# A change to a kernel

A Trainium2 kernel in raw Bass. Each change is traced through the code before it is run; then its result is given, and at the end why.

## The inputs

From the reference program:

~~~python
D_MODEL = 1024
BATCH = 1
SEQ = 512
DEPTH = 1
DEC_BATCH = 8
DEC_SEQ = 4
PAST_LEN = 256
PAGE_SIZE = 128
HEAD_DIM = 64
H_A = 6
H_B = 6
C_GROUPS = 4
C_GROUP_DIM = 64
W_A = H_A * HEAD_DIM
W_B = H_B * HEAD_DIM
W_C = C_GROUPS * C_GROUP_DIM
MIX_WIDTH = W_A + W_B + W_C
IN_WIDTH = 3 * W_A + 3 * W_B + 2 * W_C
MOBA_BLOCK = 256
MOBA_TOPK = 3
MOBA_QBLOCK = 64
SB_QBLOCK = 128
CHUNK = 128
D_FF = 4 * D_MODEL
DEEPNORM_ALPHA = (2 * DEPTH) ** 0.25
DEEPNORM_BETA = (8 * DEPTH) ** -0.25
LN_EPS = 1e-5
kernel_name = 'hymba_moba_stickbreak_gmlp_deepnorm_step'
_drawn_inputs = setup_inputs
def setup_inputs(seed: int = 0) -> dict:
    key = jax.random.key(seed)
    ks = jax.random.split(key, 24)
    n_pages = PAST_LEN // PAGE_SIZE
    n_used = DEC_BATCH * n_pages
    n_pool = n_used + n_used // 4
    f32 = jnp.float32
    nrm = lambda k, shape, s: jax.random.normal(k, shape, f32) * s
    cshape = (DEPTH, n_pool, PAGE_SIZE, H_A, HEAD_DIM)
    cshape_b = (DEPTH, n_pool, PAGE_SIZE, H_B, HEAD_DIM)
    page_table = jax.random.permutation(ks[6], n_pool)[:n_used].astype(jnp.int32).reshape(DEC_BATCH, n_pages)
    w_in = nrm(ks[7], (DEPTH, D_MODEL, IN_WIDTH), D_MODEL ** -0.5)
    col = jnp.arange(IN_WIDTH)
    is_value = ((col >= 2 * W_A) & (col < 3 * W_A)) | ((col >= 3 * W_A + 2 * W_B) & (col < 3 * W_A + 3 * W_B))
    w_in = w_in * jnp.where(is_value, DEEPNORM_BETA, 1.0).astype(f32)
    return {
        'x_prompt': nrm(ks[0], (BATCH, SEQ, D_MODEL), 1.0),
        'x_sample': nrm(ks[1], (DEC_BATCH, DEC_SEQ, D_MODEL), 1.0),
        'cache_k_a': nrm(ks[2], cshape, 1.0),
        'cache_v_a': nrm(ks[3], cshape, 1.0),
        'cache_k_b': nrm(ks[4], cshape_b, 1.0),
        'cache_v_b': nrm(ks[5], cshape_b, 1.0),
        'page_table': page_table,
        'ln_in_g': 1.0 + nrm(ks[8], (D_MODEL,), 0.02),
        'ln_in_b': nrm(ks[9], (D_MODEL,), 0.02),
        'w_in': w_in,
        'w_out': nrm(ks[10], (DEPTH, MIX_WIDTH, D_MODEL), MIX_WIDTH ** -0.5 * DEEPNORM_BETA),
        'w_spatial': nrm(ks[11], (DEPTH, C_GROUPS, CHUNK, CHUNK), CHUNK ** -0.5),
        'b_spatial': 1.0 + nrm(ks[12], (DEPTH, C_GROUPS, CHUNK), 0.1),
        'ln_c_g': 1.0 + nrm(ks[13], (DEPTH, C_GROUPS, C_GROUP_DIM), 0.02),
        'ln_c_b': nrm(ks[14], (DEPTH, C_GROUPS, C_GROUP_DIM), 0.02),
        'ln1_g': 1.0 + nrm(ks[15], (DEPTH, D_MODEL), 0.02),
        'ln1_b': nrm(ks[16], (DEPTH, D_MODEL), 0.02),
        'w_ff1': nrm(ks[17], (DEPTH, D_MODEL, D_FF), D_MODEL ** -0.5 * DEEPNORM_BETA),
        'w_ff2': nrm(ks[18], (DEPTH, D_FF, D_MODEL), D_FF ** -0.5 * DEEPNORM_BETA),
        'ln2_g': 1.0 + nrm(ks[19], (DEPTH, D_MODEL), 0.02),
        'ln2_b': nrm(ks[20], (DEPTH, D_MODEL), 0.02),
    }
def setup_inputs(seed=0):
    import zlib
    import numpy as np
    out = dict(_drawn_inputs(seed))
    spreads = {}
    factors = {'b_spatial': 2.86,
     'ln_c_b': 2.917,
     'ln1_g': 7.824,
     'ln1_b': 7.8,
     'ln2_g': 8.055,
     'ln2_b': 8.361}
    for name, (base, spread) in spreads.items():
        noise = np.random.default_rng([zlib.crc32(name.encode()), seed]).standard_normal(out[name].shape)
        drawn = base * np.exp(spread * noise) if base else spread * noise
        out[name] = __import__('jax').numpy.asarray(drawn.astype(out[name].dtype))
    for name, factor in factors.items():
        out[name] = (out[name] * factor).astype(out[name].dtype)
    return out
~~~

## The kernel

This version passes the check below. Parts that the changes do not touch are left out, as marked.

~~~python
from contextlib import ExitStack
import numpy as np
from concourse import mybir
ALU = mybir.AluOpType
ACT = mybir.ActivationFunctionType
AX_X = mybir.AxisListType.X
F32 = mybir.dt.float32
F32R = mybir.dt.float32r
I32 = mybir.dt.int32
P = 128
D_MODEL = 1024
KT = D_MODEL // P
SEQ = 512
NB = 8
NQ = 4
NS = NB * NQ
T = SEQ + NS
QT = SEQ // P
CUT = NS + 2 * P
WIDE = (T - CUT, CUT)
SAMPLES, PROMPT = slice(0, NS), slice(NS, T)
HD = 64
H = 6
PAIRS = H // 2
W_ATT = H * HD
GROUPS = 4
W_C = GROUPS * HD
# ... lines 28 to 30 left out
CHUNK = 128
# ... lines 32 to 40 left out
SK = PAST + NS
IN_UNITS = 22
OUT_UNITS = D_MODEL // P
FG = 4
# ... lines 45 to 47 left out
STAGE = 2
RING = 4
# ... lines 50 to 55 left out
X_ORDER = (QT, *range(QT))
C_TILE = (2, 3, 0, 1)
Y_ORDER = (0, 1, QT, 2, 3)
def tile_cols(t):
    return SAMPLES if t == QT else slice(NS + P * t, NS + P * (t + 1))
def _pack(*sizes):
    at, out = 0, {}
    for name, cols in sizes:
# ... lines 64 to 66 left out
CONST, CONSTS = _pack(("ident", P), ("below_neg", P), ("upto", P), ("mean", P))
# ... lines 68 to 70 left out
def hybrid_layer(nc, x_prompt, x_sample, weights, cache_k_a, cache_v_a, cache_k_b, cache_v_b,
# ... lines 72 to 83 left out
    rows = [P] * QT + [NS]
    with ExitStack() as ctx:
        def sb(name, shape, dt=F32, to=None):
            return (to or ctx).enter_context(nc.sbuf_tensor(name, shape, dt))
        def sem(name):
            return ctx.enter_context(nc.semaphore(name))
        cst = sb("cst", [P, CONSTS])
        h_hi = sb("h_hi", [P, KT, T], F32R)
        h_lo = sb("h_lo", [P, KT, T], F32R)
        m_hi = sb("m_hi", [P, KT, T], F32R)
        m_lo = sb("m_lo", [P, KT, T], F32R)
        w_raw = sb("w_raw", [P, STAGE, KT * P])
        w_hi = sb("w_hi", [P, RING, KT * P], F32R)
        w_lo = sb("w_lo", [P, RING, KT * P], F32R)
        lnp = sb("lnp", [P, 4, KT])
        eps = sb("eps", [P, 1])
        warm = sb("warm", [P, 1])
        qbd = [sb(f"qbd{y}", [P, NB, PAIRS, 32]) for y in range(2)]
# ... lines 102 to 114 left out
        xin = sb("xin", [P, QT + 1, D_MODEL], to=ph)
        x_n = sb("x_n", [P, KT, T], to=ph)
        dist = sb("dist", [P, SEQ], to=ph)
        x_st = sb("x_st", [P, QT + 1, 12], to=ph)
        x_mv = sb("x_mv", [P, QT + 1, 2], to=ph)
        x_sd = sb("x_sd", [P, QT + 1], to=ph)
        x_rs = sb("x_rs", [P, QT + 1], to=ph)
        x_sh = sb("x_sh", [P, QT + 1], to=ph)
# ... lines 123 to 139 left out
        left = sb("left", [P, 2, SEQ], to=pr)
# ... lines 141 to 144 left out
        q_st = sb("q_st", [P, 2, 2, SEQ], F32R, to=pr)
# ... lines 146 to 153 left out
        wbd = sb("wbd", [NS, GROUPS, NS], to=sa)
# ... lines 155 to 177 left out
        wo_hi = sb("wo_hi", [P, OUT_UNITS - RING, KT * P], F32R, to=wo)
        wo_lo = sb("wo_lo", [P, OUT_UNITS - RING, KT * P], F32R, to=wo)
        wo.close()
        ln2 = sb("ln2", [P, 2, D_MODEL], to=ff)
        y_n = sb("y_n", [P, QT + 1, D_MODEL], to=ff)
# ... lines 183 to 188 left out
        acc = ctx.enter_context(nc.psum_tensor("acc", [P, 4, 512], F32))
        s_bank = [ctx.enter_context(nc.psum_tensor(f"s_bank{j}", [P, 512], F32)) for j in range(2)]
        t_bank = ctx.enter_context(nc.psum_tensor("t_bank", [P, 512], F32))
        o_bank = ctx.enter_context(nc.psum_tensor("o_bank", [P, 512], F32))
        def c_(name, r=P, lo=0, hi=None):
            where, t = (CONST, cst) if name in CONST else (S_CONST, s_cst)
            at, n = where[name]
            if t is s_cst and at < S_ROWS:
                t = s_rows
            elif t is s_cst:
                at -= S_ROWS
            return t[0:r, at + lo:at + (n if hi is None else hi)]
        def ident(r):
            return c_("ident", r, 0, r)
        x_loaded = [sem(f"x_loaded{j}") for j in range(QT + 1)]
        const_loaded, const2_loaded, s_const_loaded = sem("const_loaded"), sem("const2_loaded"), sem("s_const_loaded")
        pages_loaded = sem("pages_loaded")
        x_stat = sem("x_stat")
        x_std = sem("x_std")
# ... lines 208 to 216 stand in the diff
        hi_done, lo_done = sem("hi_done"), sem("lo_done")
        half_done = sem("half_done")
        acc_act, acc_dve = sem("acc_act"), sem("acc_dve")
        z_copied, q_copied = sem("z_copied"), sem("q_copied")
        q_stack_hi, q_stack_lo = sem("q_stack_hi"), sem("q_stack_lo")
        k_stack_hi, k_stack_lo = sem("k_stack_hi"), sem("k_stack_lo")
# ... lines 223 to 270 left out
        y_std = sem("y_std")
        y_rec = sem("y_rec")
        y_copied = sem("y_copied")
        y_pool_scaled, y_pool_done = sem("y_pool_scaled"), sem("y_pool_done")
        y_centred, y_dve_done = sem("y_centred"), sem("y_dve_done")
# ... lines 276 to 284 stand in the diff
            i, s = divmod(n, 8)
            return i, s, s // 2, s % 2, P * (s // 2 + 1)
        OWN = (slice(0, HD), slice(HD, P))
        Q_PARTS = (slice(0, 2 * P), slice(2 * P, SEQ))
        def k_st(i):
            return (m_hi, m_lo)[i % 2][:, 6:8, PROMPT]
        def pt_bank(n):
            return t_bank[:, :] if n % 2 == 0 else acc[:, 2, :]
        def y_banks(o):
            return ((s_bank[0][:, :], s_bank[1][:, :]), (t_bank[:, :], o_bank[:, :]),
                    (acc[:, 2, :], acc[:, 3, :]))[o % 3]
        def last_bank(q):
            return acc[:, q % (4 if q < KT else 2), 0:WIDE[1 - q // KT]]
        TURNS = [(0, 0), (0, 1), (1, 0), (1, 1), (2, 0), (2, 1), (3, 0), (4, 0), (3, 1), (4, 1)]
        def turned(o, j):
            return TURNS.index((o, j)) + 1
# ... lines 301 to 303 left out
        def keys_sem(n):
            return kp_loaded[K_SLOT[n]], 16 * PAGES * (K_SLOT[:n].count(K_SLOT[n]) + 1)
        def values_of(gi, b4, pg):
            if (gi, b4) in V_IN_KEYS:
                return keys_of(V_IN_KEYS[gi, b4])[:, pg].rearrange("p c k -> p (c k)")
            if gi == 1:
                return w_raw[:, b4, W_ATT * pg:W_ATT * (pg + 1)]
# ... lines 311 to 313 left out
        def halves(hf):
            return (slice(CUT, T), slice(0, CUT))[hf]
# ... lines 316 to 326 left out
        OUT_ORDER = [(0, m) for m in range(RING)] + [(1, 0)] + [(0, m) for m in range(RING, KT)] \
# ... lines 328 to 345 left out
        def _(sp):
            at, n = CONST["ident"]
            for t in X_ORDER[:2]:
                sp.dma_start(x_rows_sb(t), x_rows[t]).then_inc(x_loaded[t], 16)
            sp.dma_start(cst[:, at:at + n], consts[:, at:at + n]).then_inc(const_loaded, 16)
            sp.dma_start(lnp[:, :, :], ln_cols).then_inc(const_loaded, 16)
            for t in X_ORDER[2:]:
# ... lines 353 to 385 left out
            for u in range(IN_UNITS + 1, IN_UNITS + RING):
# ... lines 387 to 402 left out
            sp.wait_ge(lo_done, IN_UNITS + RING)
# ... lines 404 to 424 left out
            for u in range(IN_UNITS + RING, FF0):
                load_first(u)
            def segment(kind, par, prev, c):
                for j in range(FG):
                    load_unit(c["unit"] + j, (FF0 + j) % STAGE, c["unit"] + (j - STAGE + 1))
            mlp(sp, segment)
            for j, row in enumerate((ln2_g, ln2_b)):
                sp.dma_start(ln2[:, j, :], row.to_broadcast([P, D_MODEL])).then_inc(ln2_loaded, 16)
            def store(o, j, done, count):
                t = Y_ORDER[o]
                dst = y_prompt[0, P * t:P * (t + 1), :] if t < QT else y_sample.rearrange("b t d -> (b t) d")
                sp.wait_ge(done, count)
                sp.dma_start(dst[:, 512 * j:512 * (j + 1)],
                             y_n[0:rows[t], o, 512 * j:512 * (j + 1)]).then_inc(y_written, 16)
# ... lines 439 to 444 left out
            store(4, 1, y_dve_done, 4)
            sp.wait_ge(y_written, 16 * 2 * (QT + 1))
            for j in range(2):
                sp.wait_ge(kv_out[j], 16 * 6)
            sp.wait_ge(samples_written, 16 * 5)
# ... lines 450 to 456 stand in the diff
                                            w_hi[:, slot, part].bitcast(F32), ALU.subtract)
                op.then_inc(lo_done, 1)
# ... lines 459 to 471 stand in the diff
            for h in range(H):
                pool.tensor_scalar(sid_r[:, h, :], c_("ident"), SLOPES[h], None, ALU.mult).then_inc(bias_ready, 1)
            lo_part(3, 3 % STAGE, 3)
            pool.tensor_copy(id_r[:, :], c_("ident")).then_inc(bias_ready, 1)
            pool.tensor_copy(below_r[:, :], c_("below_neg")).then_inc(bias_ready, 1)
            def keep_samples(i):
                y, p = divmod(i, PAIRS)
                if i == 0:
                    pool.wait_ge(zeroed, 3)
                pool.wait_ge(acc_act, 3 * i + 3)
                pool.wait_ge(acc_dve, 3 * i + 3)
                for h in range(2):
                    r = slice(HD * h, HD * (h + 1))
                    pool.tensor_copy(qbd[y][r, :, p, 8 * p + NQ * h:8 * p + NQ * (h + 1)],
                                     z_q[i % 2][r, SAMPLES].rearrange("d (b q) -> d b q", q=NQ)).then_inc(q_copied, 1)
                    pool.wait_ge(q_copied, 2 * i + h + 1)
                pool.tensor_copy(k_new[y][:, p, :], z_kv[i % 2][:, 0, SAMPLES]).then_inc(z_copied, 1)
            for u in range(4, IN_UNITS + RING):
                lo_part(u % RING, u % STAGE, u)
                if u in (10, 12):
                    pool.wait_ge(s_const_loaded, 32)
                    a = 2 * ((u - 10) // 2)
                    src = c_("s_bias" if a == 0 else "s_neg")
                    pool.tensor_copy(sb_r[:, a:a + 2, :], src.rearrange("p (g k) -> p g k", k=SK)).then_inc(sb_ready, 1)
                if u >= 7 and (u - 7) % 3 == 0 and (u - 7) // 3 < 6:
                    pool.wait_ge(lo_done, u + 1)
# ... lines 498 to 501 left out
            for j, row in enumerate((lnc_g, lnc_b)):
# ... lines 503 to 508 left out
            pool.wait_ge(wbd_zero, 1)
            for b in range(NB):
                pool.dma_start(wbd[NQ * b:NQ * (b + 1), :, NQ * b:NQ * (b + 1)],
                               w_spatial[0:NQ, :, 0:NQ]).then_inc(g_loaded, 16)
            pool.wait_ge(g_loaded, 16 * (3 + GROUPS + NB))
            for g in range(GROUPS):
# ... lines 515 to 521 stand in the diff
                                            wo_hi[:, u - IN_UNITS - RING, part].bitcast(F32), ALU.subtract)
                op.then_inc(lo_done, 1)
            for u in range(FF0, FF0 + RING):
                lo_part(u % RING, u % STAGE, u)
            pool.wait_ge(mean_copied, 2)
            for k in range(DVE_CENTRES, KT):
                pool.tensor_tensor(res[:, k, halves(1)], res[:, k, halves(1)], mean_b[:, halves(1)],
                                   ALU.subtract).then_inc(centred_pool, 1)
            pool.wait_ge(norm1_lo, 2 * KT)
            for k in range(KT):
                pool.tensor_scalar(res[:, k, :], res[:, k, :], lnp[:, 3, k:k + 1], ALPHA, ALU.add,
                                   ALU.mult).then_inc(res_scaled, 1)
            first = [True]
            def segment(kind, par, prev, c):
# ... lines 536 to 538 left out
                for j in range(FG):
                    lo_part((FF0 + j) % RING, (FF0 + j) % STAGE, c["unit"] + j)
            mlp(pool, segment)
            pool.wait_ge(ln2_loaded, 32)
            for n in range(6):
                o, j = n // 2, (1, 0)[n % 2]
                r, cols = rows[Y_ORDER[o]], slice(512 * j, 512 * (j + 1))
                y = y_n[0:r, o, cols]
                pool.wait_ge(y_copied, n + 1)
                pool.tensor_tensor(y, y, ln2[0:r, 0, cols], ALU.mult).then_inc(y_pool_scaled, 1)
                pool.wait_ge(y_pool_scaled, n + 1)
                pool.tensor_tensor(y, y, ln2[0:r, 1, cols], ALU.add).then_inc(y_pool_done, 1)
        @block.scalar
        def _(act):
            def hi_part(slot, stage, u, used, loaded):
                if used is not None:
                    act.wait_ge(half_done, used)
# ... lines 556 to 595 stand in the diff
                if i >= 2 and j == 0:
                    act.wait_ge(z_copied, i - 1)
                    act.wait_ge(q_stack_lo, 8 * (i - 1))
                if i >= 2 and j == 1:
                    act.wait_ge(k_stack_lo, 2 * (i - 1))
                if j == 0:
                    act.activation(z_q[i % 2][:, halves(0)], src, ACT.Copy, scale=SCALE).then_inc(acc_act, 1)
                else:
                    act.activation(z_kv[i % 2][:, j - 1, halves(0)], src, ACT.Copy).then_inc(acc_act, 1)
            def stack_q_hi(i, part):
                cols = Q_PARTS[part]
                act.wait_ge(acc_act, 3 * i + 1)
                act.wait_ge(acc_dve, 3 * i + 1)
                if i:
                    act.wait_ge(s_ready, 8 * (i - 1) + 4 * (part + 1))
                for h in range(2):
                    src = z_q[i % 2][OWN[h], NS + cols.start:NS + cols.stop]
                    for order in range(2):
                        act.activation(q_st[OWN[h ^ order], h, order, cols], src, ACT.Copy).then_inc(q_stack_hi, 1)
            def stack_k_hi(i):
                act.wait_ge(acc_act, 3 * i + 2)
                act.wait_ge(acc_dve, 3 * i + 2)
                for h in range(2):
                    act.activation(k_st(i)[OWN[h], h, :], z_kv[i % 2][OWN[h], 0, PROMPT], ACT.Copy).then_inc(k_stack_hi, 1)
            for u in range(3):
                read_half(u)
                hi_unit(u + RING)
                if u == 0:
                    stack_q_hi(0, 0)
                elif u == 1:
# ... lines 626 to 628 left out
            def probs(n):
# ... lines 630 to 633 left out
                else:
                    act.wait_ge(s_ready, n + 1)
                    act.wait_ge(p_scaled, n - 1)
                    act.activation(keep[:, b, 0:L], s_bank[b][:, 0:L], ACT.Sigmoid, scale=-1.0)
                if n >= 3:
                    act.wait_ge(pt_ready, n - 2)
                if i < PAIRS:
                    act.activation(prob[:, n % 3, 0:L], s_bank[b][:, 0:L], ACT.Exp, bias=nmx[:, b:b + 1],
                                   accum_out=rsum[:, b:b + 1]).then_inc(p_written, 1)
                else:
                    act.activation(prob[:, n % 3, 0:L], s_bank[b][:, 0:L], ACT.Sigmoid).then_inc(p_written, 1)
            def keep_turned(n):
                i, s, t, h, L = item(n)
                act.wait_ge(pt_ready, n + 1)
                act.activation(prob_t[h][:, t * (t + 1) // 2:(t + 1) * (t + 2) // 2, :],
                               pt_bank(n)[:, 0:L].rearrange("p (k q) -> p k q", q=P), ACT.Copy).then_inc(pt_read, 1)
            for n in range(ITEMS + 4):
# ... lines 651 to 653 left out
                if n < ITEMS and s < 2:
# ... lines 655 to 658 left out
                    dst = (k_tok, v_tok)[s][i % 2]
                    act.activation(dst[:, :, :], acc[:, 3, :], ACT.Copy).then_inc(kv_act, 1)
                    act.wait_ge(kv_act, 2 * i + s + 1)
                    act.dma_start(kv_prompt[y][s][:, :, P * p:P * (p + 1)], dst[:, :, :]).then_inc(kv_out[i % 2], 16)
# ... lines 663 to 752 left out
            def squares(hf):
                for k in range(KT):
# ... lines 755 to 760 left out
                    act.activation(sq[:, k, 0:WIDE[hf]], res[:, k, halves(hf)], ACT.Square).then_inc(sq_done, 1)
            def std(hf):
                act.wait_ge(var_ready, hf + 1)
                act.activation(sd_b[:, halves(hf)], (t_bank, o_bank)[hf][:, 0:WIDE[hf]], ACT.Sqrt,
                               bias=eps[:, 0:1]).then_inc(std_done, 1)
            def affine(hf):
                for k in range(KT):
                    act.wait_ge(scaled, KT * hf + k + 1)
                    act.activation(h_hi[:, k, halves(hf)], res[:, k, halves(hf)], ACT.Identity,
                                   bias=lnp[:, 3, k:k + 1]).then_inc(norm1_hi, 1)
# ... lines 771 to 778 left out
            def segment(kind, par, prev, c):
# ... lines 780 to 788 left out
                for j in range(FG):
                    if kind == "up" and prev is not None:
                        act.wait_ge(half_done, (c["tile"] + j) * 2 + 1)
                        act.wait_ge(hid_squared, c["up"] * FG + (j - 3))
                        act.activation(relu[:, j, halves(0)], acc[:, 2 * (j % 2), 0:WIDE[0]],
                                       ACT.Relu).then_inc(acc_act, 1)
# ... lines 795 to 797 left out
                    if isinstance(u, int) and u + RING >= UNITS:
                        continue
                    used = j + 1 + UPS if prev is None else 2 * (j + 1) if kind == "up" else 4 * (j + 1)
                    hi_part((FF0 + j) % RING, (FF0 + j) % STAGE, u + RING, c["tile"] * 2 + used,
                            c["unit"] * (16 // STAGE) + 16 * ((j + RING) // STAGE + 1))
            mlp(act, segment)
            for o in range(QT + 1):
                r = rows[Y_ORDER[o]]
                act.wait_ge(y_aggregated, o + 1)
                act.activation(y_sd[0:r, o:o + 1], y_mv[0:r, o, 1:2], ACT.Sqrt, bias=eps[0:r, 0:1]).then_inc(y_std, 1)
# ... lines 808 to 810 left out
                for j in (1, 0):
                    act.activation(y_n[0:r, o, 512 * j:512 * (j + 1)], y_banks(o)[j][0:r, :], ACT.Identity,
                                   bias=y_sh[0:r, o:o + 1], scale=y_rs[0:r, o:o + 1]).then_inc(y_copied, 1)
        @block.vector
        def _(dve):
            def x_scale(o):
                t = X_ORDER[o]
                r = rows[t]
                dve.wait_ge(x_std, o + 1)
                dve.reciprocal(x_rs[0:r, t:t + 1], x_sd[0:r, t:t + 1]).then_inc(x_factors, 1)
# ... lines 821 to 827 stand in the diff
                    dve.bn_stats(x_st[0:r, t, 6 * j:6 * j + 6],
# ... lines 829 to 860 stand in the diff
                if i >= 2 and j == 0:
                    dve.wait_ge(z_copied, i - 1)
                    dve.wait_ge(q_stack_hi, 8 * (i - 1))
                if i >= 2 and j == 1:
                    dve.wait_ge(k_stack_hi, 2 * (i - 1))
                if j == 0:
                    dve.tensor_scalar(z_q[i % 2][:, halves(1)], src, SCALE, None, ALU.mult).then_inc(acc_dve, 1)
                else:
                    dve.tensor_copy(z_kv[i % 2][:, j - 1, halves(1)], src).then_inc(acc_dve, 1)
            def stack_q_lo(i, part):
                cols = Q_PARTS[part]
                for h in range(2):
                    dve.wait_ge(q_stack_hi, 8 * i + 4 * part + 2 * h + 1)
                    z = z_q[i % 2][OWN[h], NS + cols.start:NS + cols.stop]
                    hi = q_st[OWN[h], h, 0, cols].bitcast(F32)
                    for order in range(2):
                        dve.tensor_tensor(q_st[OWN[1 - (h ^ order)], h, order, cols], z, hi,
                                          ALU.subtract).then_inc(q_stack_lo, 1)
            def stack_k_lo(i):
                for h in range(2):
                    dve.wait_ge(k_stack_hi, 2 * i + h + 1)
                    dve.tensor_tensor(k_st(i)[OWN[1 - h], h, :], z_kv[i % 2][OWN[h], 0, PROMPT],
                                      k_st(i)[OWN[h], h, :].bitcast(F32), ALU.subtract).then_inc(k_stack_lo, 1)
# ... lines 884 to 889 left out
            def row_max(n):
# ... lines 891 to 893 left out
                dve.tensor_reduce(mx[:, b:b + 1], s_bank[b][:, 0:L], AX_X, ALU.max).then_inc(row_maxed, 1)
                dve.wait_ge(row_maxed, n + 1)
                dve.tensor_scalar(nmx[:, b:b + 1], mx[:, b:b + 1], -1.0, None, ALU.mult).then_inc(max_ready, 1)
            def normalise(n):
# ... lines 898 to 902 left out
                dve.tensor_scalar(prob[:, n % 3, 0:L], prob[:, n % 3, 0:L], rinv[:, b:b + 1], None,
                                  ALU.mult).then_inc(p_scaled, 1)
            def stick(n):
# ... lines 906 to 909 left out
                dve.tensor_tensor_scan(left[:, b, 0:L][:, ::-1], back, back, 1.0, ALU.mult,
                                       ALU.min).then_inc(stick_left, 1)
                dve.wait_ge(stick_left, n - 8 * PAIRS + 1)
                dve.tensor_tensor(prob[:, n % 3, 0:L - 1], prob[:, n % 3, 0:L - 1], left[:, b, 1:L],
                                  ALU.mult).then_inc(p_scaled, 1)
            dve.wait_ge(const2_loaded, 32)
            for n in range(ITEMS + 4):
# ... lines 917 to 921 left out
                elif 8 * PAIRS < n <= ITEMS:
                    stick(n - 1)
                if n < ITEMS and s == 2:
                    y, p = divmod(i, PAIRS)
                    dve.wait_ge(kv_turned, 3 * i + 3)
                    dve.tensor_copy(kv_new[y][:, :, P * p:P * (p + 1)],
                                    acc[0:NS, 3, 0:2 * P].rearrange("t (w c) -> t w c", w=2)).then_inc(kv_new_ready, 1)
# ... lines 929 to 947 left out
            def s_max(g):
                dve.wait_ge(s_scores_done, g + 1)
                at = 4 * g
# ... lines 951 to 993 left out
            for gi in range(1, 5):
# ... lines 995 to 1009 left out
                dst = slice(16 * grp, 16 * (grp + 1))
# ... lines 1011 to 1116 left out
            def norm2_centre(o, j):
                cols = slice(512 * j, 512 * (j + 1))
                dve.scalar_tensor_tensor(y_n[:, o, cols], y_banks(o)[j], y_mv[:, o, 0:1], ln2[:, 0, cols],
                                         ALU.subtract, ALU.mult).then_inc(y_centred, 1)
            def norm2_finish(o, j, centred_count):
                cols = slice(512 * j, 512 * (j + 1))
# ... lines 1123 to 1125 left out
            def segment(kind, par, prev, c):
                if kind == "up" and prev is None:
# ... lines 1128 to 1130 left out
                    def relu_second(j):
                        dve.wait_ge(half_done, 2 * c["tile"] + UPS + j + 1)
                        dve.tensor_scalar(relu[:, j, halves(1)], acc[:, 2 * (j % 2) + 1, 0:WIDE[1]], 0.0, None,
                                          ALU.max).then_inc(acc_dve, 1)
# ... lines 1135 to 1137 left out
                    for j in range(UPS):
# ... lines 1139 to 1142 left out
                        dve.wait_ge(acc_dve, c["dve"] + j + 1)
                        up_tile(j, par, halves(1), hid_squared, j + 1, hid_hi_done, j + 1).then_inc(hid_lo_done, 1)
                elif kind == "up":
                    for j in range(UPS):
                        done = c["up"] * FG + (j + 1)
                        dve.wait_ge(half_done, (c["tile"] + j) * 2 + 2)
                        dve.tensor_scalar(relu[:, j, halves(1)], acc[:, 2 * (j % 2) + 1, 0:WIDE[1]], 0.0, None,
                                          ALU.max).then_inc(acc_dve, 1)
                        dve.wait_ge(acc_act, c["act"] + (j + 1))
                        dve.wait_ge(acc_dve, c["dve"] + (j + 1))
                        up_tile(j, par, slice(0, T), hid_squared, done, hid_hi_done, done).then_inc(hid_lo_done, 1)
                elif kind == "down":
                    for m in range(DOWNS):
                        for hf in range(2):
                            dve.wait_ge(half_done, (c["tile"] + m) * 2 + (hf + 1))
                            if m == 0 and hf == 0:
                                dve.wait_ge(res_scaled, KT)
                            dve.tensor_tensor(res[:, m, halves(hf)], res[:, m, halves(hf)],
                                              acc[:, 2 * (m % 2) + hf, 0:WIDE[hf]], ALU.add).then_inc(acc_dve, 1)
                else:
                    for q in range(2 * DOWNS):
                        hf, m = 1 - q // DOWNS, q % DOWNS
                        dve.wait_ge(half_done, c["tile"] * 2 + q + 1)
                        dve.tensor_tensor(res[:, m, halves(hf)], res[:, m, halves(hf)],
                                          last_bank(q), ALU.add).then_inc(acc_dve, 1)
                        if q >= DOWNS:
# ... lines 1169 to 1175 left out
                            elif step == 0:
# ... lines 1177 to 1193 left out
            dve.wait_ge(y_aggregated, 5)
            norm2_centre(4, 0)
            norm2_scale(4)
            norm2_centre(4, 1)
            dve.wait_ge(y_rec, 8)
            norm2_finish(4, 0, 3)
# ... lines 1200 to 1224 stand in the diff
                    w = (wh, wh, wl)[pas]
                    x = (hi, lo, hi)[pas]
                    last = k == len(ks) - 1 and pas == 2
                    mm = pe.matmul(out, w[:, slot, cols(k)], x[:, ks[k], halves(hf)],
                                   start=(k == 0 and pas == 0), stop=last)
                    if last:
                        mm.then_inc(half_done, 1)
            def cols(k):
                return slice(P * k, P * (k + 1))
            def in_unit(u, c):
                if c == 0:
                    pe.wait_ge(lo_done, u + 1)
                    if u:
                        pe.wait_ge(acc_act, u)
                if c == 4 and u:
                    pe.wait_ge(acc_dve, u)
# ... lines 1241 to 1255 stand in the diff
                b = n % 2
                if n >= 2:
                    pe.wait_ge(p_written, n - 1)
                if s == 0:
                    pe.wait_ge(k_stack_hi, 2 * (i + 1))
# ... lines 1261 to 1264 left out
                out = s_bank[b]
                q = q_st[:, h, :, P * t:P * (t + 1)]
                k = k_st(i)[:, h, 0:L]
                if i < PAIRS:
                    pe.matmul(out[:, 0:L], sid_r[:, 2 * i + h, :], dist_r[:, SEQ - L:SEQ], start=True, stop=False)
# ... lines 1270 to 1275 left out
            def turn_probs(n):
# ... lines 1277 to 1280 left out
                for kb in range(t + 1):
                    mm = pe.transpose(pt_bank(n)[:, P * kb:P * (kb + 1)], prob[:, n % 3, P * kb:P * (kb + 1)], ident(P))
                mm.then_inc(pt_ready, 1)
            def values(n):
# ... lines 1285 to 1290 left out
                for kb in range(t + 1):
                    for hh in range(2):
                        r = slice(HD * hh, HD * (hh + 1))
                        mm = pe.matmul(o_bank[r, P * t:P * (t + 1)], v_tok[i % 2][:, kb, r],
                                       prob_t[hh][:, t * (t + 1) // 2 + kb, :], start=(kb == 0), stop=(kb == t))
                mm.then_inc(o_ready, 1)
            def turn_kv(i, s):
                src = z_kv[i % 2]
                if s == 0:
                    pe.wait_ge(acc_act, 3 * i + 3)
                    pe.wait_ge(acc_dve, 3 * i + 3)
# ... lines 1302 to 1305 left out
                if s < 2:
                    for t in range(QT):
                        mm = pe.transpose(acc[:, 3, P * t:P * (t + 1)], src[:, s, tile_cols(t)], ident(P))
                else:
                    for w in range(2):
                        mm = pe.transpose(acc[0:NS, 3, P * w:P * (w + 1)], src[:, w, SAMPLES], ident(P))
                mm.then_inc(kv_turned, 1)
            fill = [(u, c) for u in range(3, IN_UNITS) for c in range(8)]
            for n in range(ITEMS + 4):
                i, s = divmod(n, 8)
                if n < ITEMS:
                    if s == 0:
                        pe.wait_ge(acc_act, 3 * i + 2)
                        pe.wait_ge(acc_dve, 3 * i + 2)
                    scores(n)
                for uc in fill[3 * n:3 * n + 1]:
                    in_unit(*uc)
# ... lines 1323 to 1355 left out
            for t in range(QT):
                for ct in range(2):
                    mm = pe.transpose(acc[:, t // 2, W_C * (t % 2) + P * ct:W_C * (t % 2) + P * (ct + 1)],
                                      z_c[:, 2 + ct, tile_cols(t)], ident(P))
            mm.then_inc(vt_ready, 1)
            def s_scores(gi):
# ... lines 1362 to 1370 left out
                for new in range(2):
                    for p in range(PAIRS):
                        for b4 in range(4):
                            out = t_bank[32 * b4:32 * (b4 + 1), slice(PAST, SK) if new else slice(0, PAST)]
                            keys = k_new[y][:, p, :] if new else keys_of(4 * gi + b4)[:, :, p, :]
                            mm = pe.matmul(out, qbd[y][:, 4 * grp + b4, p, :], keys, start=False,
# ... lines 1377 to 1387 left out
            def s_values(g):
# ... lines 1389 to 1392 left out
                for pg in range(PAGES + 1):
                    for b4 in range(4):
# ... lines 1395 to 1400 left out
                        else:
                            mm = pe.matmul(s_bank[0][r, 0:W_ATT], s_pt[0:NS, 2, r], kv_new[y][:, 1, :], start=False,
                                           stop=True, tile_position=(0, 32 * b4))
                mm.then_inc(s_values_done, 1)
            def s_pick(g):
# ... lines 1406 to 1410 left out
                for p in range(PAIRS):
                    mm = pe.matmul(s_bank[1][:, 16 * p:16 * (p + 1)], s_own[:, P * p:P * (p + 1)], c_("s_pick"),
                                   start=True, stop=True)
                mm.then_inc(s_picked, 1)
            def mix_rows():
                pe.wait_ge(v_steps, 8)
                pe.wait_ge(wsp_ready, 2 * GROUPS)
                for j in range(2):
                    for ch in range(QT):
                        for g2 in range(2):
                            g = 2 * j + g2
                            mm = pe.matmul(acc[HD * g2:HD * (g2 + 1), j, CHUNK * ch:CHUNK * (ch + 1)],
                                           vt[:, ch, HD * g:HD * (g + 1)], wsp[:, g, :], start=True, stop=True)
                    mm.then_inc(mix_ready, 1)
            def mix_samples():
                pe.wait_ge(s_lo_done, 3)
                for j in range(2):
                    for g2 in range(2):
                        g = 2 * j + g2
                        mm = pe.matmul(s_bank[1][HD * g2:HD * (g2 + 1), 64 + NS * j:64 + NS * (j + 1)],
# ... lines 1431 to 1434 left out
            for ct in range(2):
                mm = pe.transpose(acc[0:NS, 0, P * ct:P * (ct + 1)], z_c[:, 2 + ct, SAMPLES], ident(P))
# ... lines 1437 to 1541 left out
            def turn_stream(o, j, ms=range(4)):
                t = Y_ORDER[o]
                for m in ms:
                    mm = pe.transpose(y_banks(o)[j][0:rows[t], P * m:P * (m + 1)],
# ... lines 1546 to 1555 left out
def constants():
    c = np.zeros((P, CONSTS + SEQ), np.float32)
    s = np.zeros((P, S_CONSTS), np.float32)
    def put(name, a):
        to, where = (c, CONST) if name in CONST else (s, S_CONST)
        at, n = where[name]
# ... lines 1562 to 1575 left out
    for grp in range(2):
        at = np.arange(grp * SK, (grp + 1) * SK)
        own = (new >= 0) & (new // NQ == 4 * grp + b)
# ... lines 1579 to 1588 left out
def split_units(w_in, w_out, w_ff1, w_ff2):
    def columns(w, at, n=P):
# ... lines 1591 to 1599 left out
    def down(g):
        rows = w_ff2[P * FG * g:P * FG * (g + 1)]
# ... lines 1602 to 1646 left out
~~~

## The check

Each version is built for the chip and then run in the instruction-level simulator with its race detector on. The run must end, and the outputs must be finite and agree with the reference within bounds. A version can fail by a data race, a semaphore race, a deadlock, NaN or inf, wrong values, a read of memory that it has not written, or a refusal by the build. The simulator fills memory that was never written with NaN and refuses most reads of bytes that still belong to an earlier tile.

## Change 1, to the kernel above

~~~diff
--- before.py
+++ after.py
@@ -208,9 +208,9 @@
         x_factors = sem("x_factors")
         x_norm, x_norm_dve = sem("x_norm"), sem("x_norm_dve")
         xt_ready = sem("xt_ready")
-        xn_even, xn_odd = sem("xn_even"), sem("xn_odd")
-        hi_even, hi_odd = sem("hi_even"), sem("hi_odd")
-        h_even, h_odd = sem("h_even"), sem("h_odd")
+        xn_dve, xn_act = sem("xn_dve"), sem("xn_act")
+        x_hi, x_lo = sem("x_hi"), sem("x_lo")
+        w0_hi, w0_lo = sem("w0_hi"), sem("w0_lo")
         zeroed = sem("zeroed")
         bias_ready, sb_ready = sem("bias_ready"), sem("sb_ready")
         w_loaded = [sem(f"w_loaded{j}") for j in range(STAGE)]
@@ -276,9 +276,12 @@
         y_written = sem("y_written")
         def x_rows_sb(t):
             return xin[0:rows[t], t, :]
-        def xt_banks(k):
-            a, b = ((acc[:, 2, :], acc[:, 3, :]), (t_bank[:, :], o_bank[:, :]))[k % 2]
-            return a[:, 0:SEQ], b[:, 0:NS]
+        def x_step(q):
+            hf, k = 1 - q // KT, q % KT
+            bank = (s_bank[0], s_bank[1], t_bank, o_bank)[q % 4]
+            return hf, k, bank[:, 0:WIDE[hf]], q % 4 == 3
+        def first_bank(u, hf):
+            return acc[:, 2 * (u % 2) + hf if u < 2 else hf, 0:WIDE[hf]]
         def out_bank(q):
             return acc[:, (q + 2) % 4, 0:WIDE[OUT_ORDER[q][0]]]
         def item(n):
@@ -450,7 +453,7 @@
         @block.gpsimd
         def _(pool):
             def lo_part(slot, stage, u):
-                pool.wait_ge(hi_done, u + 1)
+                pool.wait_ge(hi_done, u)
                 for a in range(0, KT * P, 2 * P):
                     part = slice(a, a + 2 * P)
                     op = pool.tensor_tensor(w_lo[:, slot, part], w_raw[:, stage, part],
@@ -459,13 +462,14 @@
             pool.memset(eps[:, :], EPS).then_inc(zeroed, 1)
             for y in range(2):
                 pool.memset(qbd[y][:, :, :, :], 0.0).then_inc(zeroed, 1)
-            lo_part(0, 0, 0)
-            for k in range(0, KT, 2):
-                pool.wait_ge(hi_even, k // 2 + 1)
-                pool.tensor_tensor(h_lo[:, k, :], x_n[:, k, :], h_hi[:, k, :].bitcast(F32),
-                                   ALU.subtract).then_inc(h_even, 1)
-                if k == 0:
-                    lo_part(1, 1 % STAGE, 1)
+            pool.wait_ge(w_loaded[0], 16)
+            pool.tensor_copy(w_hi[:, 0, :], w_raw[:, 0, :]).then_inc(w0_hi, 1)
+            pool.wait_ge(w0_hi, 1)
+            for a in range(4):
+                part = slice(2 * P * a, 2 * P * (a + 1))
+                pool.tensor_tensor(w_lo[:, 0, part], w_raw[:, 0, part], w_hi[:, 0, part].bitcast(F32),
+                                   ALU.subtract).then_inc(w0_lo if a < 3 else lo_done, 1)
+            lo_part(1, 1, 1)
             lo_part(2, 2 % STAGE, 2)
             pool.wait_ge(const2_loaded, 32)
             pool.tensor_copy(dist_r[:, :], dist[:, :]).then_inc(bias_ready, 1)
@@ -515,7 +519,7 @@
                 pool.tensor_tensor(wsp[:, g, :], wsp[:, g, :], c_("upto"), ALU.mult).then_inc(wsp_ready, 1)
                 pool.tensor_tensor(wbd[:, g, :], wbd[:, g, :], c_("s_chunk", NS), ALU.mult).then_inc(wsp_ready, 1)
             for u in range(IN_UNITS + RING, FF0):
-                pool.wait_ge(hi_done, u + 1)
+                pool.wait_ge(hi_done, u)
                 for a in range(0, KT * P, 2 * P):
                     part = slice(a, a + 2 * P)
                     op = pool.tensor_tensor(wo_lo[:, u - IN_UNITS - RING, part], w_raw[:, u % STAGE, part],
@@ -556,40 +560,52 @@
                 act.wait_ge(w_loaded[stage], loaded)
                 act.activation(w_hi[:, slot, :], w_raw[:, stage, :], ACT.Copy).then_inc(hi_done, 1)
             def hi_unit(u):
-                hi_part(u % RING, u % STAGE, u, 2 * (u - RING + 1) if u >= RING else None, 16 * (u // STAGE + 1))
+                hi_part(u % RING, u % STAGE, u, max(3, 2 * (u - RING + 1)), 16 * (u // STAGE + 1))
             act.wait_ge(zeroed, 1)
             act.activation(warm[:, :], eps[:, :], ACT.Sqrt)
-            for o in range(QT + 2):
-                if o <= QT:
-                    t = X_ORDER[o]
-                    r = rows[t]
-                    act.wait_ge(x_stat, 3 * (o + 1))
-                    act.activation(x_sd[0:r, t:t + 1], x_mv[0:r, t, 1:2], ACT.Sqrt,
-                                   bias=eps[0:r, 0:1]).then_inc(x_std, 1)
-                if o == QT + 1:
-                    hi_unit(0)
-                elif o:
-                    t = X_ORDER[o - 1]
-                    r = rows[t]
-                    act.wait_ge(x_factors, 2 * o)
-                    act.activation(xin[0:r, t, :], xin[0:r, t, :], ACT.Identity, bias=x_sh[0:r, t:t + 1],
-                                   scale=x_rs[0:r, t:t + 1]).then_inc(x_norm, 1)
+            def x_std_step(o):
+                t = X_ORDER[o]
+                r = rows[t]
+                act.wait_ge(x_stat, 3 * (o + 1))
+                act.activation(x_sd[0:r, t:t + 1], x_mv[0:r, t, 1:2], ACT.Sqrt,
+                               bias=eps[0:r, 0:1]).then_inc(x_std, 1)
+            def x_normal(o, cols):
+                t = X_ORDER[o]
+                r = rows[t]
+                act.wait_ge(x_factors, 2 * (o + 1))
+                act.activation(xin[0:r, t, cols], xin[0:r, t, cols], ACT.Identity, bias=x_sh[0:r, t:t + 1],
+                               scale=x_rs[0:r, t:t + 1]).then_inc(x_norm, 1)
+            def x_high(q):
+                hf, k, bank, own = x_step(q)
+                if own:
+                    act.wait_ge(xt_ready, q + 1)
+                    act.activation(x_n[:, k, halves(hf)], bank, ACT.Identity, bias=lnp[:, 1, k:k + 1],
+                                   scale=lnp[:, 0, k:k + 1]).then_inc(xn_act, 1)
+                    act.wait_ge(xn_act, q // 4 + 1)
+                else:
+                    act.wait_ge(xn_dve, q - q // 4 + 1)
+                act.activation(h_hi[:, k, halves(hf)], x_n[:, k, halves(hf)], ACT.Copy).then_inc(x_hi, 1)
+            for o in range(2):
+                x_std_step(o)
+                x_normal(o, slice(0, D_MODEL))
+            x_std_step(2)
+            x_normal(2, slice(0, D_MODEL // 2))
+            x_normal(2, slice(D_MODEL // 2, D_MODEL))
+            x_std_step(3)
             act.wait_ge(const_loaded, 32)
-            for k in range(1, KT, 2):
-                act.wait_ge(xt_ready, k + 1)
-                for dst, src in zip((PROMPT, SAMPLES), xt_banks(k)):
-                    act.activation(x_n[:, k, dst], src, ACT.Identity, bias=lnp[:, 1, k:k + 1],
-                                   scale=lnp[:, 0, k:k + 1]).then_inc(xn_odd, 1)
-                act.wait_ge(xn_odd, k + 1)
-                act.activation(h_hi[:, k, :], x_n[:, k, :], ACT.Copy).then_inc(hi_odd, 1)
-                if k == 1:
-                    hi_unit(1)
-            hi_unit(2)
-            hi_unit(3)
+            for q in range(2 * KT):
+                x_high(q)
+                if q == 1:
+                    x_normal(3, slice(0, D_MODEL))
+                if q in (3, 9, 13):
+                    hi_part((1, 2, 3)[(3, 9, 13).index(q)], (1, 0, 1)[(3, 9, 13).index(q)],
+                            (1, 2, 3)[(3, 9, 13).index(q)], None, (16, 32, 32)[(3, 9, 13).index(q)])
+                if q == 4:
+                    x_std_step(4)
             def read_half(u):
                 i, j = divmod(u, 3)
-                act.wait_ge(half_done, 2 * u + 1)
-                src = acc[:, 0, 0:WIDE[0]]
+                act.wait_ge(half_done, 2 * u + 1 if u >= 3 else (3, 4, 6)[u])
+                src = acc[:, 0, 0:WIDE[0]] if u >= 3 else first_bank(u, 0)
                 if u >= 18:
                     act.activation(z_c[:, C_TILE[u - 18], halves(0)], src, ACT.Copy).then_inc(acc_act, 1)
                     return
@@ -821,7 +837,8 @@
                 dve.wait_ge(x_factors, 2 * o + 1)
                 dve.scalar_tensor_tensor(x_sh[0:r, t:t + 1], x_mv[0:r, t, 0:1], -1.0, x_rs[0:r, t:t + 1],
                                          ALU.mult, ALU.mult).then_inc(x_factors, 1)
-            for o, t in enumerate(X_ORDER):
+            def x_stats(o):
+                t = X_ORDER[o]
                 r = rows[t]
                 dve.wait_ge(x_loaded[t], 16)
                 for j in range(2):
@@ -829,32 +846,44 @@
                                  xin[0:r, t, 512 * j:512 * (j + 1)]).then_inc(x_stat, 1)
                 dve.wait_ge(x_stat, 3 * o + 2)
                 dve.bn_aggr(x_mv[0:r, t, :], x_st[0:r, t, :]).then_inc(x_stat, 1)
-                if o:
-                    x_scale(o - 1)
-            x_scale(QT)
-            dve.wait_ge(x_factors, 2 * (QT + 1))
-            t = X_ORDER[QT]
-            dve.tensor_scalar(xin[:, t, :], xin[:, t, :], x_rs[:, t:t + 1], x_sh[:, t:t + 1], ALU.mult,
-                              ALU.add).then_inc(x_norm_dve, 1)
+            def x_value(q):
+                hf, k, bank, other = x_step(q)
+                if not other:
+                    dve.wait_ge(xt_ready, q + 1)
+                    dve.tensor_scalar(x_n[:, k, halves(hf)], bank, lnp[:, 0, k:k + 1], lnp[:, 1, k:k + 1],
+                                      ALU.mult, ALU.add).then_inc(xn_dve, 1)
+            def x_rest(q):
+                hf, k, bank, other = x_step(q)
+                dve.wait_ge(x_hi, q + 1)
+                if other:
+                    dve.wait_ge(xn_act, q // 4 + 1)
+                else:
+                    dve.wait_ge(xn_dve, q - q // 4 + 1)
+                dve.tensor_tensor(h_lo[:, k, halves(hf)], x_n[:, k, halves(hf)],
+                                  h_hi[:, k, halves(hf)].bitcast(F32), ALU.subtract).then_inc(x_lo, 1)
+            for o in range(3):
+                x_stats(o)
+                x_scale(o)
+            x_stats(3)
             dve.wait_ge(const_loaded, 32)
-            def x_odd(k):
-                dve.wait_ge(hi_odd, (k + 1) // 2)
-                dve.tensor_tensor(h_lo[:, k, :], x_n[:, k, :], h_hi[:, k, :].bitcast(F32),
-                                  ALU.subtract).then_inc(h_odd, 1)
-            for k in range(0, KT, 2):
-                dve.wait_ge(xt_ready, k + 1)
-                for dst, src in zip((PROMPT, SAMPLES), xt_banks(k)):
-                    dve.tensor_scalar(x_n[:, k, dst], src, lnp[:, 0, k:k + 1], lnp[:, 1, k:k + 1],
-                                      ALU.mult, ALU.add).then_inc(xn_even, 1)
-                dve.wait_ge(xn_even, k + 2)
-                dve.tensor_copy(h_hi[:, k, :], x_n[:, k, :]).then_inc(hi_even, 1)
-                if k >= 2:
-                    x_odd(k - 1)
-            x_odd(KT - 1)
+            x_value(0)
+            x_scale(3)
+            for q in range(2 * KT):
+                if q + 1 < 2 * KT:
+                    x_value(q + 1)
+                x_rest(q)
+                if q == 4:
+                    x_stats(4)
+                if q == 5:
+                    x_scale(4)
+                    dve.wait_ge(x_factors, 2 * (QT + 1))
+                    t = X_ORDER[QT]
+                    dve.tensor_scalar(xin[:, t, :], xin[:, t, :], x_rs[:, t:t + 1], x_sh[:, t:t + 1], ALU.mult,
+                                      ALU.add).then_inc(x_norm_dve, 1)
             def read_half(u):
                 i, j = divmod(u, 3)
-                dve.wait_ge(half_done, 2 * u + 2)
-                src = acc[:, 1, 0:WIDE[1]]
+                dve.wait_ge(half_done, 2 * u + 2 if u >= 3 else (1, 2, 5)[u])
+                src = acc[:, 1, 0:WIDE[1]] if u >= 3 else first_bank(u, 1)
                 if u >= 18:
                     dve.tensor_copy(z_c[:, C_TILE[u - 18], halves(1)], src).then_inc(acc_dve, 1)
                     return
@@ -1200,25 +1229,25 @@
             norm2_finish(4, 1, 4)
         @block.tensor
         def _(pe):
-            def turn_x(k, ts=range(QT + 1)):
-                if k >= 2:
-                    pe.wait_ge((xn_even, xn_odd)[k % 2], 2 * (k // 2))
-                main, rest = xt_banks(k)
-                for t in ts:
-                    if k == 0:
-                        pe.wait_ge(*((x_norm, X_ORDER.index(t) + 1) if t != X_ORDER[-1] else (x_norm_dve, 1)))
-                    if t < QT:
-                        pe.transpose(main[:, P * t:P * (t + 1)], xin[:, t, P * k:P * (k + 1)], ident(P))
-                    else:
-                        pe.transpose(rest, xin[0:NS, QT, P * k:P * (k + 1)], ident(NS)).then_inc(xt_ready, 1)
+            def spin(count):
+                zeros = qbd[0][:, :, :, :].rearrange("p b c q -> p (b c q)")
+                for _ in range(count):
+                    pe.matmul(acc[:, 0, :], zeros[:, 0:P], zeros[:, 0:SEQ], start=True, stop=True)
+            def turn_x(q, t):
+                hf, k, bank, _ = x_step(q)
+                at = 0 if t == QT else NS + P * t if t < 2 else P * (t - 2)
+                mm = pe.transpose(bank[:, at:at + rows[t]], xin[0:rows[t], t, P * k:P * (k + 1)], ident(rows[t]))
+                if t in (1, 3):
+                    mm.then_inc(xt_ready, 1)
+            pe.wait_ge(zeroed, 2)
+            spin(4)
             pe.wait_ge(const_loaded, 32)
-            for t in range(QT - 1):
-                for k in range(2):
-                    turn_x(k, (t,))
-            for k in range(2):
-                turn_x(k, (QT - 1, QT))
-            for k in range(2, 6):
-                turn_x(k)
+            for o, t in enumerate((QT, 0, 1)):
+                pe.wait_ge(x_norm, o + 1)
+                for q in range(4):
+                    turn_x(q, t)
+                if o == 1:
+                    spin(1)
             def product(wh, wl, slot, cols, hi, lo, ks, out, hf, part=slice(None)):
                 work = [(k, pas) for k in range(len(ks)) for pas in range(3)]
                 for k, pas in work[part]:
@@ -1241,15 +1270,42 @@
                 hf = c // 4
                 product(w_hi, w_lo, u % RING, cols, h_hi, h_lo, range(KT), acc[:, hf, 0:WIDE[hf]], hf,
                         slice(6 * (c % 4), 6 * (c % 4 + 1)))
-            for u in range(3):
-                for c in range(8):
-                    if u == 0 and c < 4:
-                        pe.wait_ge(h_even, c + 1)
-                        pe.wait_ge(h_odd, c + 1)
-                    in_unit(u, c)
-                    if u == 0 and c == 0:
-                        turn_x(6)
-                        turn_x(7)
+            def first_unit(u, q):
+                hf, k, _, _ = x_step(q)
+                product(w_hi, w_lo, u, cols, h_hi, h_lo, range(KT), first_bank(u, hf), hf, slice(3 * k, 3 * k + 3))
+            def turn_next(q):
+                if q == 4:
+                    pe.wait_ge(x_norm, 4)
+                if q == KT:
+                    pe.wait_ge(x_norm, 5)
+                    pe.wait_ge(x_norm_dve, 1)
+                for t in (QT, 0, 1) if q < KT else (2, 3):
+                    turn_x(q, t)
+            for q in range(KT):
+                pe.wait_ge(x_lo, q + 1)
+                if q % 2 == 0:
+                    pe.wait_ge(*((w0_lo, q // 2 + 1) if q < 6 else (lo_done, 1)))
+                first_unit(0, q)
+                turn_next(q + 4)
+                if q == 4:
+                    pe.wait_ge(lo_done, 2)
+                if q >= 4:
+                    first_unit(1, q - 4)
+            for q in range(4, KT):
+                first_unit(1, q)
+                pe.wait_ge(x_lo, KT + q - 3)
+                turn_next(q + 8)
+            for q in range(KT, 2 * KT):
+                pe.wait_ge(x_lo, q + 1)
+                first_unit(0, q)
+                first_unit(1, q)
+            pe.wait_ge(lo_done, 3)
+            pe.wait_ge(acc_dve, 1)
+            for q in range(KT):
+                first_unit(2, q)
+            pe.wait_ge(acc_act, 1)
+            for q in range(KT, 2 * KT):
+                first_unit(2, q)
             pe.wait_ge(bias_ready, H + 3)
             def scores(n):
                 i, s, t, h, L = item(n)
~~~

### Trace

1. Hunks in order.
 - Semaphores: `xn_even/odd`, `hi_even/odd`, `h_even/odd` become `xn_dve, xn_act, x_hi, x_lo, w0_hi, w0_lo`.
 - `xt_banks` becomes `x_step(q)` (s_bank0, s_bank1, t_bank, o_bank) and `first_bank(u, hf)` (acc banks).
 - Pool: `lo_part` and the wo loop wait `hi_done >= u`; unit 0's hi and lo are both made on Pool.
 - Act: `hi_unit` threshold, split x normalisation, `x_high`, `hi_part` for units 1 to 3, `read_half` thresholds.
 - DVE: `x_stats`, `x_value`, `x_rest`, `read_half` thresholds.
 - PE: `spin`, `turn_x(q, t)`, `first_unit`, and a new order of units 0 to 2.

2. Shapes. T = 544, CUT = 288, WIDE = (256, 288). `halves(0)` = 288:544 and `halves(1)` = 0:288. In `x_step`, q 0..7 gives hf 1 and q 8..15 gives hf 0. For hf 1, QT goes to column 0 (32 wide), t=0 to 32, t=1 to 160, ending at 288. For hf 0, t=2 goes to 0 and t=3 to 128. The bank widths match.

3. `hi_done` counts. Act's `hi_part` no longer covers unit 0, so units 1, 2, 3 give counts 1, 2, 3 and unit u gives count u. `lo_part(u)` waits u, which agrees, as does the wo loop. Does anything else wait on `hi_done` with u+1? The SP loads could, for reuse of `w_raw`; line 386 is left out, but the visible `sp.wait_ge(lo_done, IN_UNITS + RING)` uses `lo_done`. `lo_done`: Pool's fourth part of unit 0 increments it, so unit u still ends at u+1.

4. `w0_lo`: parts a=0,1,2 increment it, a=3 increments `lo_done`. PE at q=0,2,4 waits 1,2,3 and at q=6 waits `lo_done` 1. Part a covers columns 256a to 256a+256, which is k=2a, 2a+1. `first_unit(0,q)` uses `cols(k)`. This closes. `w0_lo` at 1 does not prove part 0 by other increments: Pool increments in order. `w0_hi` is seen by PE through the lo parts, which followed `pool.wait_ge(w0_hi, 1)`.

5. `w_raw` and loaded counts. Unit 1: stage 1, loaded 16; unit 2: stage 0, 32; unit 3: stage 1, 32. `hi_unit(u + RING)` for u=4: 16*(4//2+1)=48. Unit 2's load into stage 0 must wait unit 0's `lo_done` 1; Pool reads `w_raw` stage 0 for both hi and lo before that. If the loads also wait on a Act `hi_done`, the line is out of sight. This does not fail on printed lines.

6. PE first pass. `spin(4)` waits `zeroed` 2, i.e. eps plus qbd[0]. qbd[0] free size is 8*3*32=768, so 0:512 and 0:128 fit. fp32 by fp32, output acc bank 0. Later `first_bank(0,0)` = acc[:,0] starts with start=True. `spin(1)` sits before the first unit. PE to PE into bank 0 is in order. Does `keep_samples` write qbd[0] while spin reads it? It waits `acc_act` 3, which PE work precedes. That is ordered transitively: `acc_act` 3 comes after `half_done`, which comes after the spins in PE order.

7. Turns. For q=0..3 with QT, 0, 1: `x_norm` 1, 2, 3. Act's `x_normal` for o=0, 1 gives 1, 2; o=2 is split, giving 3 and 4; o=3 gives 5. X_ORDER is (4,0,1,2,3), so o=2 is t=1. q 0..3 read columns 0:512 of t=1, the first half, so `x_norm` 3 is right. q=4 waits 4. At q=8, `x_norm` 5 (t=2) and `x_norm_dve` 1 (t=3). `turn_next(q+4)` for q=0..7 covers 4..11; `turn_next(q+8)` for q=4..7 covers 12..15. At `turn_next(8)`, called in iteration q=4, PE waits `x_norm` 5 and `x_norm_dve` 1.

8. Deadlock test there. PE at q=4: before `turn_next(8)` it has issued turns 0..7, so `xt_ready` reaches 8. Act emits `x_normal(3)` after x_high(1), needing `x_factors` 8; DVE's `x_scale(3)` follows `x_value(0)` and needs `x_std` 4, issued by Act before the loop. `x_high(q)` for 2..4: q=3 needs xt_ready 4, fine; q=4 needs `xn_dve` 4. Then Act's `x_std_step(4)` needs `x_stat` 15, from `x_stats(4)` in DVE after `x_rest(4)`. DVE at q=4 does `x_value(5)` (xt_ready 6), then `x_rest(4)` (x_hi 5). Act gives x_hi 5 in x_high(4), before the std step. Then DVE q=5: `x_value(6)` needs xt_ready 7, from `turn_next(6)`, which is PE iteration 2. `x_rest(5)` needs x_hi 6, from x_high(5), after `x_std_step(4)`, whose `x_stat` came at q=4. `x_scale(4)` follows with `x_std` 5. No cycle. `hi_part(1)` after q=3 needs only a load; PE's `lo_done` 2 needs it.

9. `xn_dve` indices: non-own q in order 0,1,2,4,5,6: counts 1,2,3,4,5,6. For q=4, q - 1 + 1 = 4, correct; q=6: 6-1+1=6, correct; q=14: 14-3+1=12, correct. `xn_act`: q=3 gives 1, q=15 gives 4, matching.

10. Bank reuse. `turn_x(q+4)` overwrites bank q%4, which was read by `x_value(q)` or Act. PE waited `x_lo` q+1 in iteration q, and `x_rest(q)` came after `x_hi(q)` and the value. For q+8 with q=4..7: wait `x_lo >= KT+q-3`, i.e. 9..12, rewriting banks for 12..15, whose previous holders are q 8..11: x_lo 9 covers q=8. Correct. DVE's and Act's half reads share no bank at the same time, since each q has one reader. `x_value(5)` reads s_bank1 while PE turns t_bank.

11. Does `xt_ready` count mean q order? The initial nest is o outer, q inner; increments only for t=1, thus q=0..3 give 1..4. For q≥8 the increment is on t=3. Total 16. PE in order.

12. `product` slices. `work` orders k then pas, and `slice(3*k, 3*k+3)` gives k's three passes; `start` at k=0,pas=0; `last` at k=7,pas=2. Interleaved groups: unit 0 hf 1 is bank acc1, unit 1 hf 1 is acc3, unit 0 hf 0 acc0, unit 1 hf 0 acc2. All distinct banks, so no `first_mm` clears another group. Transposes lie in other banks.

13. `half_done` order. Iteration q=7: unit 0 hf 1 ends, count 1. Unit 1 hf 1 ends at the second loop q=7, count 2. At q=15 unit 0 hf 0 gives 3, unit 1 hf 0 gives 4. Unit 2: hf 1 gives 5, hf 0 gives 6. DVE (1, 2, 5) for hf 1, Act (3, 4, 6) for hf 0: matches. From u=3, `in_unit` runs hf 0 first: 2u+1=7, as before.

14. Bank reuse by unit 2. `first_bank(2, hf)` = acc[:, hf]. hf 1 waits `acc_dve` 1 (unit 0's read of acc1), hf 0 waits `acc_act` 1. Those semaphores count only after `read_half(0)`. Fill unit 3 waits `acc_act` 3 at c=0 and `acc_dve` 3 at c=4. acc[:,2] and acc[:,3] held unit 1, and are used by `pt_bank(odd n)` and `turn_kv`. `turn_kv(i,0)` waits acc_act 3i+3 and acc_dve. `pt_bank` at n=1: `turn_probs(1)` follows `scores(0)`, which waits `acc_act` 2 and `acc_dve` 2 when s=0; these are unit 1's reads. It closes.

15. Act's `read_half(u)` then `hi_unit(u + RING)`: threshold max(3, 2(u-3)): u=4 gives 3, u=5 gives 4, u=6 gives 6, u=7 gives 8. Slot 0 is released by unit 0's two halves: hf 1 at count 1, hf 0 at 3, so 3 suffices. Slot 1 at 4, slot 2 at 6. Correct. Later `hi_unit` in lines 651 on uses 2*(u-3), the same.

16. Is Pool's write of `w_lo` slot 0 for unit 4 ordered? It follows `hi_done` 4, which follows half_done 3.

17. SBUF hazards on `h_hi`. `x_high` writes h_hi[:, k, half]; readers PE wait `x_lo`, after `x_hi`. Unit 2 reads everything, after `x_lo` 16. Unit 2 requires `w` via `lo_done` 3. For unit 1 `lo_done` 2 is held. Does `in_unit` of u=3 onward wait the rest? `lo_done` 4, yes.

18. `x_normal` on DVE: `x_norm_dve` t=3 waits `x_factors` 10, count 2*(4+1). `x_scale` order is 0,1,2,3,4, with `x_std` o+1, so the counts hold. Act's `x_normal(3)` waits 8. The sequence in DVE of o=0: `x_stats(0)`, then `x_scale(0)` waits `x_std` 1; Act computes that before `x_normal(0)`. No cycle for 1, 2. `x_normal(2)` twice both wait 6.

19. Does `x_value` overrun `x_n` or x_st data? Each (k, half) is written once. DVE's `x_value` needs `const_loaded` 32, waited. Act reads lnp after `const_loaded`. PE's `spin` precedes its wait, and needs no constants. Act's first `x_rest` reading of Act-written `x_n` has `xn_act`.

20. Later users of `x_n`, s_bank, t_bank and o_bank. Lines that once waited on removed names would fail as Python names, but printed code outside the diff names none. `scores(0)` writes s_bank[0] on PE after `x_lo` 16, which covers the readers. `stack_q_hi(0,0)` waits `acc_act` 1 and `acc_dve` 1. `k_st(0)` writes `m_hi`, apart from this. Any reuse of `x_n` after phase close is ordered by later semaphores; `x_n` is read only by Act and DVE before `x_lo` 16.

21. Weighed: every count, bank and slot closes. The riskiest new accesses are unit 2's overwrite of acc0 and acc1, closed by `pe.wait_ge(acc_dve, 1)` and `pe.wait_ge(acc_act, 1)`, and the re-turned banks, closed by `pe.wait_ge(x_lo, q + 1)` and `pe.wait_ge(x_lo, KT + q - 3)`. What remains open is any hidden wait on `hi_done`. The forecast is a pass.

Verdict before the run: it passes the check (chance of passing: 77 in 100).

### Result

The version passed the check. It also gave the right result on a Trainium2 chip.

## Why change 1 passed

A near version failed with a data race:

~~~text
PsumBankConflict: PSUM bank conflict (core 0): Activation READ(s_bank0) and the earlier DVE READ(s_bank0) both use PSUM bank 4, partitions 0-31, and nothing orders them: the earlier instruction is DVE instruction #19 and engine Activation is only synchronized with DVE instructions through #18.
[cut]
~~~

From that version to this one:

~~~diff
--- before.py
+++ after.py
@@ -211,5 +211,5 @@
         xn_dve, xn_act = sem("xn_dve"), sem("xn_act")
         x_hi, x_lo = sem("x_hi"), sem("x_lo")
-        w0_lo = sem("w0_lo")
+        w0_hi, w0_lo = sem("w0_hi"), sem("w0_lo")
         zeroed = sem("zeroed")
         bias_ready, sb_ready = sem("bias_ready"), sem("sb_ready")
@@ -454,5 +454,5 @@
         def _(pool):
             def lo_part(slot, stage, u):
-                pool.wait_ge(hi_done, u + 1)
+                pool.wait_ge(hi_done, u)
                 for a in range(0, KT * P, 2 * P):
                     part = slice(a, a + 2 * P)
@@ -464,6 +464,6 @@
                 pool.memset(qbd[y][:, :, :, :], 0.0).then_inc(zeroed, 1)
             pool.wait_ge(w_loaded[0], 16)
-            pool.tensor_copy(w_hi[:, 0, :], w_raw[:, 0, :]).then_inc(hi_done, 1)
-            pool.wait_ge(hi_done, 1)
+            pool.tensor_copy(w_hi[:, 0, :], w_raw[:, 0, :]).then_inc(w0_hi, 1)
+            pool.wait_ge(w0_hi, 1)
             for a in range(4):
                 part = slice(2 * P * a, 2 * P * (a + 1))
@@ -520,5 +520,5 @@
                 pool.tensor_tensor(wbd[:, g, :], wbd[:, g, :], c_("s_chunk", NS), ALU.mult).then_inc(wsp_ready, 1)
             for u in range(IN_UNITS + RING, FF0):
-                pool.wait_ge(hi_done, u + 1)
+                pool.wait_ge(hi_done, u)
                 for a in range(0, KT * P, 2 * P):
                     part = slice(a, a + 2 * P)
@@ -578,10 +578,12 @@
             def x_high(q):
                 hf, k, bank, own = x_step(q)
-                act.wait_ge(xt_ready, q + 1)
-                act.activation(h_hi[:, k, halves(hf)], bank, ACT.Identity, bias=lnp[:, 1, k:k + 1],
-                               scale=lnp[:, 0, k:k + 1]).then_inc(x_hi, 1)
                 if own:
+                    act.wait_ge(xt_ready, q + 1)
                     act.activation(x_n[:, k, halves(hf)], bank, ACT.Identity, bias=lnp[:, 1, k:k + 1],
                                    scale=lnp[:, 0, k:k + 1]).then_inc(xn_act, 1)
+                    act.wait_ge(xn_act, q // 4 + 1)
+                else:
+                    act.wait_ge(xn_dve, q - q // 4 + 1)
+                act.activation(h_hi[:, k, halves(hf)], x_n[:, k, halves(hf)], ACT.Copy).then_inc(x_hi, 1)
             for o in range(2):
                 x_std_step(o)
~~~

The place most easily broken is a bank that two engines read. `x_step` gives every q one PSUM bank. In the near version `x_high` read that bank on Act for every q, into `h_hi`, while DVE's `x_value` read the same bank for each q that is not `own`. Both waited only for `xt_ready`, so nothing ordered the two reads. The message names exactly this: an Activation READ of `s_bank0` against a DVE READ of `s_bank0`. The PSUM page of the Trainium skill states that two engines on one bank and quadrant collide, reads against reads included.

In this version the non-`own` branch waits `act.wait_ge(xn_dve, q - q // 4 + 1)`, and the `ACT.Copy` reads `x_n` in SBUF, so DVE alone reads banks s_bank0, s_bank1 and t_bank. In the `own` branch Act alone reads `o_bank`. Re-turning a bank follows `x_lo`, which lies behind the reader.

The `w0_hi` lines separate Pool's copy of unit 0 from Act's `hi_done` increments. In the near version both engines raised `hi_done`, so a count could be met by either engine. No message was shown for that, and it was not run alone.

The trace in hindsight. The forecast was right. Step 10 decided it: "since each q has one reader" is the property the near version lacked, though the step did not quote the branch in `x_high`. Step 14 closed units 0 to 2 in `acc`. Three slips, none of which bears on the verdict: step 19 says "Act's first `x_rest` reading", but `x_rest` is a DVE function, and `x_high` is Act's; step 18 says "`x_normal` on DVE", but `x_normal` is Act's function, and DVE normalises t=3 with its own `tensor_scalar`; step 3 says that line 386 is left out, but it is the printed `for u in range(IN_UNITS + 1, IN_UNITS + RING):`, and what is left out around it is lines 353 to 385 and 387 to 402. Step 3 left open whether an unseen load waits on `hi_done`, and step 5 rested on left-out load lines; the pass shows no failure from either in the simulator, and the chip gave the right result.

To carry over. When PSUM evacuation is split between engines, list every reader of each bank and quadrant and check that two engines' reads of one bank and quadrant, not only writes, are ordered. Where two engines raise one semaphore, check which increments a wait can be met by.
